# A change to a kernel

A Trainium2 kernel in Tile. Each change is traced through the code before it is run; then its result is given, and at the end why.

## The inputs

From the reference program:

~~~python
D_MODEL = 1024
BATCH = 1
SEQ = 512
DEPTH = 1
MEM_LEN = 256
CONV_W = D_MODEL
CONV_K = 3
SB_HEADS = 8
SB_HEAD_DIM = 128
SB_W = SB_HEADS * SB_HEAD_DIM
Q_BLOCK = 128
X_HEADS = 4
X_HEAD_DIM = D_MODEL // X_HEADS
D_FF = 2816
RMS_EPS = 1e-6
PROJ_SIZES = (CONV_W, CONV_W, CONV_W, SB_W, SB_W, SB_W, D_MODEL, D_MODEL)
kernel_name = 'hybrid_conv_stickbreak_macaron_layer'
_drawn_inputs = setup_inputs
def setup_inputs(seed: int = 0) -> dict:
    key = jax.random.key(seed)
    ks = jax.random.split(key, 21)
    f32 = jnp.float32
    def dense(k, shape):
        return jax.random.normal(k, shape, f32) * (shape[0] ** -0.5)
    def gain(k):
        return 1.0 + 0.01 * jax.random.normal(k, (D_MODEL,), f32)
    return {
        'x': jax.random.normal(ks[0], (BATCH, SEQ, D_MODEL), f32),
        'mem': jax.random.normal(ks[1], (BATCH, MEM_LEN, D_MODEL), f32),
        'g_ffn1': gain(ks[2]),
        'w_ffn1_gu': dense(ks[3], (D_MODEL, 2 * D_FF)),
        'w_ffn1_down': dense(ks[4], (D_FF, D_MODEL)),
        'g_mix': gain(ks[5]),
        'w_in': dense(ks[6], (D_MODEL, sum(PROJ_SIZES))),
        'b_gate': 0.01 * jax.random.normal(ks[7], (2 * D_MODEL,), f32),
        'conv_w': jax.random.normal(ks[8], (CONV_K, CONV_W), f32) * (CONV_K ** -0.5),
        'w_conv_out': dense(ks[9], (CONV_W, D_MODEL)),
        'w_attn_out': dense(ks[10], (SB_W, D_MODEL)),
        'w_o': dense(ks[11], (D_MODEL, D_MODEL)),
        'g_cross': gain(ks[12]),
        'g_mem': gain(ks[13]),
        'w_cq': dense(ks[14], (D_MODEL, D_MODEL)),
        'w_ckv': dense(ks[15], (D_MODEL, 2 * D_MODEL)),
        'w_co': dense(ks[16], (D_MODEL, D_MODEL)),
        'g_ffn2': gain(ks[17]),
        'w_ffn2_gu': dense(ks[18], (D_MODEL, 2 * D_FF)),
        'w_ffn2_down': dense(ks[19], (D_FF, D_MODEL)),
        'g_final': gain(ks[20]),
    }
def setup_inputs(seed=0):
    import zlib
    import numpy as np
    out = dict(_drawn_inputs(seed))
    spreads = {}
    factors = {'g_ffn1': 8.0,
     'g_mix': 6.147,
     'b_gate': 33.378,
     'g_cross': 64.0,
     'g_mem': 64.0,
     'g_ffn2': 64.0,
     'g_final': 34.837}
    for name, (base, spread) in spreads.items():
        noise = np.random.default_rng([zlib.crc32(name.encode()), seed]).standard_normal(out[name].shape)
        drawn = base * np.exp(spread * noise) if base else spread * noise
        out[name] = __import__('jax').numpy.asarray(drawn.astype(out[name].dtype))
    for name, factor in factors.items():
        out[name] = (out[name] * factor).astype(out[name].dtype)
    return out
~~~

## The kernel

This version passes the check below. Parts that the changes do not touch are left out, as marked.

~~~python
from contextlib import ExitStack, contextmanager
import concourse.bass as bass
import concourse.tile as tile
from concourse import mybir
from concourse._compat import with_exitstack
from concourse.masks import make_identity
F32 = mybir.dt.float32
F32R = mybir.dt.float32r
I32 = mybir.dt.int32
AF = mybir.ActivationFunctionType
ALU = mybir.AluOpType
AX = mybir.AxisListType
P = 128
S = 512
D = 1024
KC = D // P
M = 256
FF = 2816
FC = FF // P
HEADS = 8
XH = 4
EPS = 1e-6
G_FFN1, G_MIX, G_CROSS, G_MEM, G_FFN2 = (8 * i for i in range(5))
B_GC, B_GS = 40, 48
CW = 56
NCONST = 80
BLOCKS = tuple((n, min(512, FF - n)) for n in range(0, FF, 512))
def _pairs():
    out = []
    for n, w in BLOCKS:
        c, m = n // P, w // P // 2
        out += [(c + j, c + m + j) for j in range(m)]
    return out
PAIRS = _pairs()
UP = (1, 2, 5, 3, 6, 7, 4)
DOWN = (1, 5, 6, 3, 7, 2, 4)
BANK = {1: "A", 2: "B", 3: "C", 4: "A", 5: "C", 6: "A", 7: "A"}
OPENS = (1, 2, 5)
SIDE = (1, 2, 4, 7, 6, 5, 3)
WIDE = 1408
AHEAD = 2
UNITS_AHEAD, LOADS_AHEAD = 4, 5
@with_exitstack
def layer_kernel(ctx, tc, xt, xr, memt, consts, g_final, w_gu1, w_dn1, w_dt1, w_qk, w_v, w_cx, w_cb, w_gate,
                 w_mix, w_o, w_ck, w_cv, w_cq, w_co, w_gu2, w_dn2, w_dt2, out):
    nc = tc.nc
    cpool = ctx.enter_context(tc.tile_pool(name="cpool", bufs=1))
    spool = ctx.enter_context(tc.tile_pool(name="spool", bufs=4))
    psum = ctx.enter_context(tc.tile_pool(name="psum", bufs=8, space=bass.MemoryType.PSUM))
    dram = ctx.enter_context(tc.tile_pool(name="dram", bufs=1, space=bass.MemoryType.DRAM))
    kept = ctx.enter_context(tc.tile_pool(name="kept", bufs=1))
    KEPT = dict(x1=((P, 1024), 4), whi=((P, 1024), 3), wlo=((P, 1024), 3), E=((P, 4, S), 2), A=((P, S), 8),
                first=((P, 1024), 2))
    pools = {}
    def kept_tile(tag, dt=F32):
        shape, n = KEPT[tag]
        return kept.tile(list(shape), dt, tag=tag, name=nm(tag), bufs=n)
    @contextmanager
    def phase(**bufs):
        with ExitStack() as s:
            for name, n in bufs.items():
                pools[name] = s.enter_context(tc.tile_pool(name=nm(name), bufs=n, reuse_waits="tile"))
            yield
    names = {}
    def nm(base):
        names[base] = names.get(base, 0) + 1
        return f"{base}{names[base]}"
    def act_tile(dt=F32):
        return pools["a"].tile([P, S], dt, tag="a", name=nm("a"))
    def front():
        out = [(kept_tile("A", F32R), kept_tile("A", F32R)) for _ in range(4)]
        for _ in range(2):
            t = kept_tile("E", F32R)
            out += [(t[:, 0, :], t[:, 1, :]), (t[:, 2, :], t[:, 3, :])]
        return out
    def wide_tile(dt=F32):
        return pools["a"].tile([P, WIDE], dt, tag="Z", name=nm("w"), bufs=3)
    def bank(shape=(P, S)):
        return psum.tile(list(shape), F32, tag="ps", name=nm("ps"))
    def zbank():
        return psum.tile([P, S], F32, tag="ps", name=nm("z"))
    cst = cpool.tile([P, NCONST], F32, name="cst")
    def col(base, i):
        return cst[:, base + i:base + i + 1]
    ident = cpool.tile([P, P], F32, name="ident")
    ones = cpool.tile([P, P], F32, name="ones")
    nc.gpsimd.memset(ones, 1.0)
    scratch = spool.tile([P, 1], F32, tag="scratch", name="scratch", bufs=1)
# ... lines 89 to 94 left out
    def dma(out_, in_, queue="sync", **kw):
        engine = getattr(nc, queue)
        if queue in last:
            with tc.issue_after(last[queue].ins):
                last[queue] = engine.dma_start(out=out_, in_=in_, **kw)
        else:
            last[queue] = engine.dma_start(out=out_, in_=in_, **kw)
    def mul(out_, a, b):
        nc.vector.tensor_tensor(out=out_, in0=a, in1=b, op=ALU.mult)
    def split_hi(hi, src, scale=None):
        if scale is None:
            nc.scalar.activation(hi, src, AF.Copy)
        else:
            nc.scalar.activation(hi, src, AF.Copy, scale=scale)
    def split_lo(lo, src, hi, scale=None):
        if scale is None:
            nc.vector.tensor_tensor(out=lo, in0=src, in1=hi.bitcast(F32), op=ALU.subtract)
        else:
            nc.vector.scalar_tensor_tensor(out=lo, in0=src, scalar=scale, in1=hi.bitcast(F32),
                                           op0=ALU.mult, op1=ALU.subtract)
    def split(src, scale=None, room=None):
        hi, lo = room or (act_tile(F32R), act_tile(F32R))
        split_hi(hi, src, scale)
        split_lo(lo, src, hi, scale)
        return hi, lo
    def split_narrow(src, scale=None):
        t = act_tile(F32R)
        hi, lo = t[:, :M], t[:, M:]
        split_hi(hi, src, scale)
        split_lo(lo, src, hi, scale)
        return hi, lo
    def split_some(src, c):
        hi = act_tile(F32R)
        lo = act_tile(F32R)
        split_hi(hi[:, c], src[:, c])
        split_lo(lo[:, c], src[:, c], hi[:, c])
        return hi, lo
    def mm3(ps, wh, wl, xh, xl, first, last, **kw):
        nc.tensor.matmul(ps, wh, xh, start=first, stop=False, **kw)
        nc.tensor.matmul(ps, wh, xl, start=False, stop=False, **kw)
        nc.tensor.matmul(ps, wl, xh, start=False, stop=last, **kw)
    prog = []
    def step(fn, block=None, half=0, width=P):
        prog.append((fn, block, half, width))
# ... lines 139 to 145 left out
        def load():
            block = blocks[len(raws)]
            raws.append([])
            for half in range(2):
                raw = kept_tile("x1")
                dma(raw, block[:, half * 1024:(half + 1) * 1024])
                raws[-1].append(raw)
        def prepare(n):
            _, block, half, width = prog[n]
            at = next(i for i, b in enumerate(blocks) if b is block)
            while len(raws) < min(at + 2, len(blocks)):
                load()
            hi, lo = kept_tile("whi", F32R), kept_tile("wlo", F32R)
            src = raws[at][half]
            split_hi(hi, src)
            split_lo(lo, src, hi)
            parts[n] = tuple(t.rearrange("p (k c) -> p k c", c=width) for t in (hi, lo))
# ... lines 163 to 174 left out
    held = []
    def evacuate(fn):
        if held:
            held.append(fn)
        else:
            fn()
    def hold():
        held.append(None)
    def release():
        fns = held[1:]
        held.clear()
        for fn in fns:
            fn()
    def tile_step(block, half, xs, evac, n=S, k0=0, ktot=KC, box=None):
        box = {} if box is None else box
        def fn(hi, lo):
            nk = hi.shape[1]
            if k0 == 0:
                box["ps"] = bank((P, n))
            ps = box["ps"]
            for k in range(nk):
                mm3(ps, hi[:, k, :], lo[:, k, :], *xs[k0 + k], k0 + k == 0, k0 + k == ktot - 1)
            if k0 + nk == ktot:
                evacuate(lambda: evac(ps))
        step(fn, block, half)
# ... lines 200 to 216 left out
    class Norm:
        def __init__(self, n=S, room=act_tile):
            self.n, self.acc, self.room = n, None, room
        def square(self, h):
            sq = self.room()[:, :self.n]
            nc.scalar.activation(sq, h, AF.Square)
            return sq
        def add(self, h):
            sq = self.square(h)
            if self.acc is None:
                self.acc = sq
            else:
                nc.vector.tensor_tensor(out=self.acc, in0=self.acc, in1=sq, op=ALU.add)
        def reduce(self, last=None):
            nt = self.n // P
            ps = zbank()
            parts = [self.acc] if last is None else [self.acc, last]
            for part in parts:
                for t in range(nt):
                    nc.tensor.matmul(ps[:, t:t + 1], part[:, t * P:(t + 1) * P], ones[:, 0:1],
                                     start=part is self.acc and t == 0, stop=part is parts[-1],
                                     skip_group_check=True)
            self.newton(ps[:, :nt])
        def newton(self, sums):
            nt = self.n // P
            v = spool.tile([P, nt], F32, tag="nv", name=nm("nv"))
            nc.vector.tensor_scalar(out=v, in0=sums, scalar1=1.0 / D, scalar2=EPS, op0=ALU.mult, op1=ALU.add)
            yi = spool.tile([P, nt], I32, tag="nyi", name=nm("nyi"))
            nc.vector.tensor_scalar(out=yi, in0=v.bitcast(I32), scalar1=1, scalar2=None,
                                    op0=ALU.logical_shift_right)
            y0 = spool.tile([P, nt], I32, tag="ny0", name=nm("ny0"))
            nc.vector.tensor_scalar(out=y0, in0=yi, scalar1=-1.0, scalar2=float(0x5F3759DF),
                                    op0=ALU.mult, op1=ALU.add)
            y = y0.bitcast(F32)
            for _ in range(3):
                a = spool.tile([P, nt], F32, tag="na", name=nm("na"))
                nc.vector.scalar_tensor_tensor(out=a, in0=y, scalar=-0.5, in1=y, op0=ALU.mult, op1=ALU.mult)
                b = spool.tile([P, nt], F32, tag="nb", name=nm("nb"))
                nc.vector.tensor_tensor(out=b, in0=a, in1=v, op=ALU.mult)
                y2 = spool.tile([P, nt], F32, tag="ny", name=nm("ny"), bufs=8)
                nc.vector.scalar_tensor_tensor(out=y2, in0=b, scalar=1.5, in1=y, op0=ALU.add, op1=ALU.mult)
                y = y2
            self.cols = y
        def diagonal(self):
            self.dg = act_tile(F32R), act_tile(F32R)
            for t in range(self.n // P):
                hi, lo = (d[:, t * P:(t + 1) * P] for d in self.dg)
                y = self.cols[:, t:t + 1]
                nc.vector.tensor_scalar(out=hi, in0=ident, scalar1=y, scalar2=None, op0=ALU.mult)
                nc.vector.scalar_tensor_tensor(out=lo, in0=ident, scalar=y, in1=hi.bitcast(F32),
                                               op0=ALU.mult, op1=ALU.subtract)
        def spread(self, copy=None):
            ps = zbank()[:, :self.n]
            for i, d in enumerate(self.dg):
                nc.tensor.matmul(ps, ones_r, d[:, :self.n], start=i == 0, stop=i == 1)
            self.row = act_tile()[:, :self.n]
            if copy is None:
                nc.vector.tensor_copy(out=self.row, in_=ps)
            else:
                copy(self.row, ps)
        def spread_and_release(self):
            self.diagonal()
            self.spread()
            release()
    class Unit:
        def __init__(self, fn, need=-1):
            self.fn, self.need, self.parts = fn, need, None
    class Plan:
        def __init__(self):
            self.steps, self.units, self.loads, self.loaded = [], [], [], 0
            self.behind = ()
        def step(self, fn):
            self.steps.append((fn, None))
        def load(self, fn):
            self.loads.append(fn)
            return len(self.loads) - 1
        def unit(self, fn, need):
            self.units.append(Unit(fn, need))
            return self.units[-1]
        def start_loads(self, upto):
            while self.loaded < min(upto, len(self.loads)):
                self.loads[self.loaded]()
                self.loaded += 1
        def run(self):
            made = 0
            place = {id(u): n for n, u in enumerate(self.units)}
            for fn, last in self.steps:
                if last is not None:
                    while made < min(place[id(last)] + 1 + UNITS_AHEAD, len(self.units)):
                        x = self.units[made]
                        self.start_loads(x.need + 1 + (LOADS_AHEAD if x.need > 3 else 2) if x.need >= 0 else 0)
                        x.parts = x.fn()
                        made += 1
                fn()
    class Weights:
        STARTS = {"x1": 0, "x2": 3, "x3": 2}
        def __init__(self, plan, tiles, n, chain, tags):
            self.plan, self.src, self.n, self.t, self.at, self.chain, self.tags = plan, tiles, n, {}, {}, chain, tags
            self.size = [q[0].shape[-1] for q in tiles]
        def load(self, x, u):
            def fn():
                t = weight_tile(self.tags[x] + ("b" if u >= 4 and x != "x2" else ""))[:, :self.size[u]]
                dma(t, self.src[u][self.STARTS[x]], "gpsimd" if place in self.plan.behind else "sync")
                self.t[x, u] = t
            place = self.at[x, u] = self.plan.load(fn)
        EARLY = {1: ("x1", 1), 2: ("x2", None), 5: ("x1", "x3", "x1"), 3: ("x3", 1), 6: ("x1", "x1", "x2"),
                 7: ("x3", None), 4: ("x2", None)}
        LATE = {**EARLY, 2: ("x2", "x2", "x1"), 6: ("x1", None), 4: ("x1", None)}
        DMA_ONLY = {**EARLY, 5: ("x1", 2), 6: ("x1", 3), 4: ("x1", None)}
        def unit(self, i, u):
            tiles = [x for x in self.chain[i] if isinstance(x, str)]
            return self.plan.unit(lambda: self.make(i, u), max(self.at[x, u] for x in tiles))
        def make(self, i, u):
            x, *then = self.chain[i]
            x = self.t[x, u]
            parity["n"] += 1
            hi, lo = (weight_tile(tag + ("" if parity["n"] % 5 < 3 else "b"), F32R) for tag in ("whi", "wlo"))
            m = self.size[u]
            split_hi(hi[:, :m], x)
            split_lo(lo[:, :m], x, hi[:, :m])
            if len(then) == 2:
                src, dst = (self.t[k, u] for k in then)
                nc.vector.tensor_tensor(out=dst, in0=dst, in1=src, op=ALU.add)
            elif then[0] is not None:
                dma(x, self.src[u][then[0]], "gpsimd", accum_op=ALU.add)
            return [(hi[:, j:j + self.n], lo[:, j:j + self.n]) for j in range(0, m, self.n)]
    def mm_strassen(ps, sides, units, first, last, **kw):
        parts = [x for u in units for x in u.parts]
        for k, ((ah, al), (bh, bl)) in enumerate(zip(sides, parts)):
            nc.tensor.matmul(ps, ah, bh, start=first and k == 0, stop=False, **kw)
            nc.tensor.matmul(ps, ah, bl, start=False, stop=False, **kw)
            nc.tensor.matmul(ps, al, bh, start=False, stop=last and k == len(parts) - 1, **kw)
    xbufs = dict(x1b=2, x2=3, x3=4, x3b=2, whib=2, wlob=2)
    parity = {"n": 0}
    def weight_tile(tag, dt=F32):
        if tag in KEPT:
            return kept_tile(tag, dt)
        return pools["w"].tile([P, 1024], dt, tag=tag, name=nm(tag), bufs=xbufs[tag])
    def side_tile(dt=F32R):
        return pools["s"].tile([P, 1024], dt, tag="side", name=nm("s"))
    def up(g, r, w_gu, begin, source, norm):
        plan, parts = Plan(), {}
        plan.behind = (4, 5, 6, 7)
        spilled = dram.tile([P, 7, len(PAIRS), 256], F32, name=nm("spilled"))
        def half(t):
            return t.rearrange("p (k c) -> p k c", c=256)
        box = {}
        def operands():
            x = [kept_tile("E") for _ in range(2)]
            box["s3"], box["s4"] = x[0][:, :, 256:], x[1][:, :, :256]
            for k in range(2):
                src = source[:, 4 * k:4 * k + 4, :] if source is not None else x[k]
                box["a11" if k == 0 else "a12"], box["a21" if k == 0 else "a22"] = src[:, :, :256], src[:, :, 256:]
            return x
        def sum_(key, out_, x, g0, y, op):
            box[key] = out_
            for k in range(4):
                nc.vector.scalar_tensor_tensor(out=out_[:, k], in0=box[x][:, k], scalar=col(g, g0 + k), in1=y[:, k],
                                               op0=ALU.mult, op1=op)
        def make_side(i):
            if i == 5:
                t = half(side_tile(F32))
                for k in range(4):
                    nc.scalar.activation(t[:, k], box["a21"][:, k], AF.Copy, scale=col(g, k))
                sum_("v", half(side_tile(F32)), "a22", 4, t, ALU.subtract)
            elif i == 3:
                sum_("w", half(side_tile(F32)), "a11", 0, box["v"], ALU.add)
                sum_("s4", box["s4"], "a12", 4, box["w"], ALU.subtract)
                nc.gpsimd.tensor_tensor(out=box["s3"], in0=box["a11"], in1=box["a21"], op=ALU.subtract)
            src, gains = {1: ("a11", 0), 2: ("a12", 4), 5: ("v", None), 3: ("s4", None), 6: ("w", None),
                          7: ("s3", 0), 4: ("a22", 4)}[i]
            src = box[src]
            hi, lo = (kept_tile("first", F32R), kept_tile("first", F32R)) if i == 1 else (side_tile(), side_tile())
            parts[i] = hi, lo
            if gains is None:
                sign = -1.0 if i in (3, 6) else None
                split_hi(half(hi), src, sign)
                split_lo(half(lo), src, half(hi), sign)
            else:
                for k in range(4):
                    gain = col(g, gains + k)
                    split_hi(half(hi)[:, k], src[:, k], gain)
                    split_lo(half(lo)[:, k], src[:, k], half(hi)[:, k], gain)
            if i == 3:
                norm()
        def evac_of(n):
            a = {}
            def copy(key, ps, scale=1.0, func=AF.Copy):
                a[key] = kept_tile("A")[:, :n]
                nc.scalar.activation(a[key], ps, func, scale=scale)
            def add(key, ps, op):
                nc.vector.tensor_tensor(out=a[key], in0=a[key], in1=ps, op=op)
            def gate(t):
                nc.vector.scalar_tensor_tensor(out=a["g", t], in0=a["g", t], scalar=r.cols[:, t:t + 1],
                                               in1=a.pop(("u", t)), op0=ALU.mult, op1=ALU.mult)
            def evac(i, t, ps):
                t2 = t + 2
                if i == 1:
                    copy(("g", t), ps)
                elif i == 2:
                    add(("g", t), ps, ALU.add)
                    nc.scalar.activation(a["g", t], a["g", t], AF.Silu, scale=r.cols[:, t:t + 1])
                elif i == 5:
                    copy(("u", t2), ps, -1.0)
                elif i == 3:
                    copy(("u", t), ps, -1.0)
                elif i == 6:
                    add(("u", t), ps, ALU.subtract)
                    gate(t)
                elif i == 7:
                    add(("u", t2), ps, ALU.subtract)
                elif i == 4:
                    copy(("g", t2), ps, r.cols[:, t2:t2 + 1], AF.Silu)
                    gate(t2)
            return a, evac
        def turn(a, j, m, place):
            e = kept_tile("E").rearrange("p k (a c) -> p (k a) c", c=256)
            for c, (chunk, order) in enumerate(((j, (2, 3, 0, 1)), (j + m, (0, 1, 2, 3)))):
                ps = bank()
                for n, t in enumerate(order):
                    nc.tensor.transpose(out=ps[:, n * P:(n + 1) * P], in_=a["g", t][:, chunk * P:(chunk + 1) * P],
                                        identity=ident)
                nc.scalar.activation(e[:, 2 * c:2 * c + 2, :].rearrange("p k c -> p (k c)"), ps, AF.Copy)
            nc.vector.tensor_tensor(out=e[:, 4:7:2, :], in0=e[:, 1:4:2, :],
                                    in1=e[:, 0:1, :].to_broadcast([P, 2, 256]), op=ALU.subtract)
            nc.vector.tensor_tensor(out=e[:, 5, :], in0=e[:, 6, :], in1=e[:, 1, :], op=ALU.add)
            nc.vector.tensor_tensor(out=e[:, 7, :], in0=e[:, 5, :], in1=e[:, 2, :], op=ALU.subtract)
            nc.gpsimd.dma_start(out=spilled[:, :, place, :], in_=e[:, 1:, :])
        place, late, row = 0, None, 0
        for b, (_, n) in enumerate(BLOCKS):
            per = 1024 // n
            units = 4 // per
            w = Weights(plan, [[w_gu[row + q * units + u] for q in range(4)] for u in range(units)], n,
                        Weights.EARLY if b else Weights.DMA_ONLY,
                        dict(x1="x2" if b == 1 else "x1", x2="x2" if b > 1 else "x1", x3="x3"))
            row += 4 * units
            for x in w.STARTS:
                for u in range(units):
                    w.load(x, u)
            a, evac = evac_of(n)
            turns = dict(zip((1, 2), late)) if late is not None else {}
            if b == 0:
                plan.step(lambda: begin(plan, operands()))
            banks = {}
            def product(i, us, t, banks, n, evac):
                opens, name = i in OPENS, (BANK[i], t)
                if opens:
                    banks[name] = bank((P, n))
                ps = banks[name]
                sides = [tuple(x[:, k * 256 + t * P:k * 256 + (t + 1) * P] for x in parts[i]) for k in range(4)]
                mm_strassen(ps, sides, us, opens, True, skip_group_check=not opens)
                evac(i, t, ps)
            for p, i in enumerate(UP):
                if p in turns:
                    plan.step(turns[p])
                if b == 0:
                    plan.unit(lambda i=i: make_side(i), -1)
                us = [w.unit(i, u) for u in range(units)]
                for t in range(2):
                    plan.steps.append((lambda i=i, us=us, t=t, banks=banks, n=n, evac=evac:
                                       product(i, us, t, banks, n, evac), us[-1]))
            m = n // P // 2
            late = [lambda a=a, j=j, m=m, p=place + j: turn(a, j, m, p) for j in range(m)]
            place += m
        for job in late:
            plan.step(job)
        plan.run()
        return spilled
    def down(spilled, res, w_dn, w_dt, before, done, between={}):
        plan, n = Plan(), len(PAIRS)
        tiles = [[w_dn[q * (n // 2) + u] for q in range(4)] for u in range(n // 2)] + [[w_dt[q] for q in range(4)]]
        w = Weights(plan, tiles, 512, Weights.LATE, dict(x1="x3", x2="x2", x3="x1"))
        banks = {}
        def side(i, a, m):
            box = {}
            def load():
                box["raw"] = side_tile(F32)[:, :m * 256]
                dma(box["raw"], spilled[:, SIDE.index(i), a:a + m, :].rearrange("p n c -> p (n c)"))
            def make():
                sign = -1.0 if i == 6 else None
                hi, lo = (side_tile(F32R)[:, :m * 256] for _ in range(2))
                split_hi(hi, box["raw"], sign)
                split_lo(lo, box["raw"], hi, sign)
                return hi, lo
            return plan.unit(make, plan.load(load))
        def evac(i, t, ps):
            t2 = t + 2
            tok, half, f = {1: (t, 0, 0.5), 2: (t, 0, 0.5), 5: (t2, 1, -0.5), 3: (t, 1, -0.5), 6: (t, 1, -0.5),
                            7: (t2, 1, -0.5), 4: (t2, 0, 0.5)}[i]
            o = res(tok, half)
            nc.vector.scalar_tensor_tensor(out=o, in0=ps.rearrange("p (m c) -> p m c", c=P), scalar=f, in1=o,
                                           op0=ALU.mult, op1=ALU.add)
            done(i, t)
        def product(i, sd, us, a, m, t):
            opens, name = i in OPENS, (BANK[i], t)
            if opens and a == 0:
                banks[name] = bank()
            ps = banks[name]
            sides = [tuple(x[:, k * 256 + t * P:k * 256 + (t + 1) * P] for x in sd.parts) for k in range(m)]
            mm_strassen(ps, sides, us, opens and a == 0, a + m == n, skip_group_check=not opens)
            if a + m == n:
                evac(i, t, ps)
        cuts = list(range(0, n, 4))
        order = [(i, a) for i in DOWN[:2] for a in cuts[:-1]] + [(i, cuts[-1]) for i in DOWN[:2]]
        order += [(i, a) for i in DOWN[2:] for a in cuts]
        for place, (i, a) in enumerate(order):
            if place == 0:
                plan.step(before)
            m = min(a + 4, n) - a
            parts = range(a // 2, (a + m + 1) // 2)
            for x, first in (("x1", 1), ("x3", 5), ("x2", 2)):
                if i == first:
                    for u in parts:
                        w.load(x, u)
            sd = side(i, a, m)
            us = [w.unit(i, u) for u in parts]
            for t in range(2):
                plan.steps.append((lambda i=i, sd=sd, us=us, a=a, m=m, t=t: product(i, sd, us, a, m, t), us[-1]))
            if (i, a) in between:
                plan.step(between[i, a])
        plan.run()
    h_all = cpool.tile([P, KC, S // P, P], F32, name="h")
    h = [h_all[:, k].rearrange("p t c -> p (t c)") for k in range(KC)]
    def residual(tok, half):
        return h_all[:, 4 * half:4 * half + 4, tok, :]
    r1, rm = Norm(), Norm()
    xm, room = [None] * KC, []
    def load_x(plan, x):
        def quarter(k, s_):
            dma(x[k][:, :, s_:s_ + 256], xt[4 * k:4 * k + 4, :, s_:s_ + 256].rearrange("k p s -> p k s"))
        dma(cst, consts)
        quarter(0, 0)
        plan.start_loads(2)
        quarter(1, 0)
        plan.start_loads(4)
        quarter(0, 256)
        quarter(1, 256)
    def squares_of(tok, half, sums):
        sq = side_tile(F32)[:, :S]
        nc.scalar.activation(sq.rearrange("p (k c) -> p k c", c=P), residual(tok, half), AF.Square,
                             accum_out=sums[:, 4 * half + tok:4 * half + tok + 1])
    def add_halves(sums, n=4):
        both = spool.tile([P, n], F32, tag="both", name=nm("both"))
        nc.vector.tensor_tensor(out=both, in0=sums[:, :n], in1=sums[:, 4:4 + n], op=ALU.add)
        return both
    def norm1():
        dma(h_all, xr, "gpsimd")
        sums = spool.tile([P, 8], F32, tag="sums1", name="sums0", bufs=2)
        for tok in range(4):
            for half in range(2):
                squares_of(tok, half, sums)
        r1.newton(add_halves(sums))
    turned = {}
    def turn_tokens(ms, ts):
        for m in ms:
            if m not in turned:
                turned[m] = bank()
        for t in ts:
            for m in ms:
                nc.tensor.transpose(out=turned[m][:, t * P:(t + 1) * P], in_=h_all[:, m, t, :], identity=ident)
    def split_turned(ms):
        for m in ms:
            ps = turned.pop(m)
            xm[m] = split(ps, col(G_MIX, m), room[(m + 4) % KC])
            nc.scalar.activation(h[m], ps, AF.Copy)
    with phase(s=12, w=1):
        spilled = up(G_FFN1, r1, w_gu1, load_x, None, norm1)
        sums = spool.tile([P, 8], F32, tag="sums1", name="sums1", bufs=2)
        def squares(i, t):
            part = {2: (t, 0), 3: (t, 1), 7: (t + 2, 1), 4: (t + 2, 0)}.get(i)
            if part is not None:
                squares_of(*part, sums)
        def upper():
            room.extend(front())
            for m in range(4, KC):
                turn_tokens([m], range(4))
                split_turned([m])
        down(spilled, residual, w_dn1, w_dt1, lambda: None, squares,
             {(2, 8): upper, (4, 4): lambda: turn_tokens(range(4), (0, 1))})
        rm.newton(add_halves(sums))
    mixer_pools = phase(a=43, c=1)
    mixer_pools.__enter__()
    fence = pools["c"].tile([P, S], F32, name="fence")
    ceil = pools["c"].tile([P, S], F32, name="ceil")
    ones_r = pools["c"].tile([P, P], F32R, name="ones_r")
    negones = pools["c"].tile([P, P], F32R, name="negones")
    negtri = pools["c"].tile([P, P], F32R, name="negtri")
    nc.vector.tensor_scalar(out=ones_r, in0=ones, scalar1=1.0, scalar2=None, op0=ALU.mult)
    def late_constants():
        nc.gpsimd.memset(fence, 1.0)
        nc.gpsimd.affine_select(out=fence[:, :P], in_=fence[:, :P], pattern=[[1, P]], compare_op=ALU.is_gt,
                                fill=0.0, base=0, channel_multiplier=-1)
        nc.gpsimd.affine_select(out=fence[:, 2 * P:], in_=fence[:, 2 * P:], pattern=[[1, 2 * P]],
                                compare_op=ALU.is_gt, fill=0.0, base=-P, channel_multiplier=-1)
        tri = act_tile()[:, :P]
        nc.gpsimd.affine_select(out=tri, in_=ones, pattern=[[-1, P]], compare_op=ALU.is_ge, fill=0.0,
                                base=0, channel_multiplier=1)
        nc.vector.tensor_scalar(out=negones, in0=ones, scalar1=-1.0, scalar2=None, op0=ALU.mult)
        nc.vector.tensor_scalar(out=negtri, in0=tri, scalar1=-1.0, scalar2=None, op0=ALU.mult)
        nc.vector.tensor_scalar(out=ceil, in0=fence, scalar1=1.0e4, scalar2=-1.0e4, op0=ALU.mult, op1=ALU.add)
    row2 = act_tile()
    qk = {}
    def ev_q(hd, ps):
        f = act_tile()
        nc.vector.scalar_tensor_tensor(out=f, in0=ps, scalar=float(P) ** -0.5, in1=rm.row,
                                       op0=ALU.mult, op1=ALU.mult)
        qk["q", hd] = split(f)
    def ev_k(hd, ps):
        f = act_tile()
        mul(f, ps, rm.row)
        qk["k", hd] = split(f)
    qk_blocks = [w_qk[hd] for hd in range(HEADS)]
    def q_step(hd):
        tile_step(qk_blocks[hd], 0, xm, lambda ps: ev_q(hd, ps))
    def k_step(hd):
        tile_step(qk_blocks[hd], 1, xm, lambda ps: ev_k(hd, ps))
    vs = {}
    def values(half):
        def ev(t, ps):
            vs[half, t] = split(ps, rm.cols[:, t:t + 1])
        rows_steps(w_v[half], xm, 4, ev)
    places = {0: (0, slice(0, S), slice(0, S)), 1: (1, slice(P, S), slice(P, S)),
              2: (2, slice(0, 256), slice(256, S)), 3: (2, slice(256, S), slice(256, S))}
    spans = {0: slice(0, S), 1: slice(P, S), 2: slice(0, S)}
    starts = {0: 0, 1: S, 2: 896}
    regions = {0: slice(0, S), 1: slice(S, 896), 2: slice(896, WIDE)}
    fenced = {0: P, 1: P, 2: S}
    zs, sps, ys, yc = {}, {}, [], []
    def scores(hd):
        qh, ql = qk.pop(("q", hd))
        kh, kl = qk.pop(("k", hd))
        z = zs[hd] = {b: zbank() for b in (2, 1, 0)}
        for j in (3, 2, 1, 0):
            b, c, cq = places[j]
            ck = slice(j * P, (j + 1) * P)
            mm3(z[b][:, c], kh[:, ck], kl[:, ck], qh[:, cq], ql[:, cq], j != 2, True, skip_group_check=j == 2)
        t = wide_tile()
        for b in (2, 1, 0):
            nc.scalar.activation(t[:, regions[b]], z[b][:, spans[b]], AF.Abs)
        nc.scalar.activation(t, t, AF.Exp, scale=-1.0)
        nc.scalar.activation(t, t, AF.Ln, bias=1.0)
        for b in (2, 1, 0):
            tb = t[:, regions[b]]
            nc.vector.scalar_tensor_tensor(out=tb, in0=z[b][:, spans[b]], scalar=0.0, in1=tb,
                                           op0=ALU.max, op1=ALU.add)
            f = fenced[b]
            mul(tb[:, :f], tb[:, :f], fence[:, :f])
        hi, lo = wide_tile(F32R), wide_tile(F32R)
        split_hi(hi, t)
        split_lo(lo, t, hi)
        later = act_tile()
        nc.vector.tensor_tensor(out=later[:, 256:], in0=t[:, 896:1152], in1=t[:, 1152:], op=ALU.add)
        after1 = split_some(later, slice(256, S))
        nc.vector.tensor_tensor(out=later[:, 256:], in0=later[:, 256:], in1=t[:, 640:896], op=ALU.add)
        nc.vector.tensor_copy(out=later[:, P:256], in_=t[:, S:640])
        after0 = split_some(later, slice(P, S))
        sps[hd] = t, (hi, lo), (after0, after1)
    av = {}
    def sticks(hd):
        z = zs.pop(hd)
        t, sp, after = sps.pop(hd)
        for b in (2, 1, 0):
            if b == 2:
                sums = [(slice(256, S), negtri, sp, slice(1152, WIDE)), (slice(0, 256), negones, sp, slice(1152, WIDE)),
                        (slice(0, 256), negtri, sp, slice(896, 1152))]
            else:
                c = slice((b + 1) * P, S)
                sums = [(c, negones, after[b], c), (spans[b], negtri, sp, regions[b])]
            for co, lhs, src, ci in sums:
                for part in range(2):
                    nc.tensor.matmul(z[b][:, co], lhs, src[part][:, ci], start=False,
                                     stop=part == 1 and lhs is negtri, skip_group_check=True)
            f = slice(spans[b].start, spans[b].start + fenced[b])
            nc.vector.tensor_tensor(out=z[b][:, f], in0=z[b][:, f], in1=ceil[:, :fenced[b]], op=ALU.min)
# ... lines 691 to 711 left out
    def ev_cc(ps):
        cv["t"] = act_tile()
        mul(cv["t"], ps, row2)
    def ev_cx(c, ps):
        p = cv["t"]
        mul(p, ps, p)
        s = act_tile()
        nc.vector.tensor_scalar(out=s, in0=p, scalar1=col(CW, 16 + c), scalar2=None, op0=ALU.mult)
        nc.vector.scalar_tensor_tensor(out=s[:, 1:], in0=p[:, :S - 1], scalar=col(CW, 8 + c), in1=s[:, 1:],
                                       op0=ALU.mult, op1=ALU.add)
        nc.vector.scalar_tensor_tensor(out=s[:, 2:], in0=p[:, :S - 2], scalar=col(CW, c), in1=s[:, 2:],
                                       op0=ALU.mult, op1=ALU.add)
        mul(s, s, rm.row)
        cv["s"] = s
    def ev_cb(late, ps):
        s = cv["s"]
        mul(s, ps, s)
        yc.append(s if late else split(s))
    gates = {}
    def ev_gate(m, j, ps, sig=True):
        t = act_tile()
        mul(t, ps, rm.row)
        gates[m, j] = t
        if sig:
            sigmoid(m, j)
    def sigmoid(m, j):
        nc.scalar.activation(gates[m, j], gates[m, j], AF.Sigmoid, bias=col((B_GC, B_GS)[j], m))
    gate_blocks = [w_gate[m] for m in range(KC)]
    def gate_step(m, j, sig=True):
        tile_step(gate_blocks[m], j, xm, lambda ps: ev_gate(m, j, ps, sig))
    LATE = 5
    step(hold)
    first = {}
    def first_part(j, ks, hi=None, lo=None):
        if hi is not None:
            first[j] = bank(), hi, lo
        ps, hi, lo = first[j]
        for k in ks:
            mm3(ps, hi[:, k, :], lo[:, k, :], *xm[k], k == 4, k == 3)
        if ks[0] == 0:
            evacuate(lambda: (ev_q, ev_k)[j](0, ps))
    step(lambda: turn_tokens(range(4), (2,)))
    step(lambda hi, lo: first_part(0, range(4, KC), hi, lo), qk_blocks[0], 0)
    def lower():
        turn_tokens(range(4), (3,))
        split_turned(range(4))
# ... lines 758 to 784 left out
    def split_late(i):
        for lst in (ys, yc):
            t = kept_tile("first", F32R) if i == 0 else None
            lst[i] = split(lst[i], room=None if t is None else (t[:, :S], t[:, S:]))
    for m in range(1, KC):
        gate_step(m, 0)
# ... lines 791 to 794 left out
    def ev_conv_out(m, ps):
        mul(gates[m, 0], gates[m, 0], ps)
    def ev_attn_out(m, ps):
        g, f = gates.pop((m, 1)), gates.pop((m, 0))
        mul(g, g, ps)
        nc.vector.tensor_tensor(out=f, in0=f, in1=g, op=ALU.add)
        mg.append(split(f))
# ... lines 802 to 806 left out
    def after_mixer(m, ps):
        nc.vector.tensor_tensor(out=h[m], in0=ps, in1=h[m], op=ALU.add)
        if not xc:
            room[:] = front()
        xc.append(split(h[m], col(G_CROSS, m), room[m]))
        rc.add(h[m])
    mx, rmem = [], Norm(M)
    def load_mem():
        for half in range(2):
            t = kept_tile("x1").rearrange("p (k c) -> p k c", c=M)
            dma(t, memt[:, half * 1024:(half + 1) * 1024].rearrange("p (k c) -> p k c", c=M))
            mx.append(t)
    def split_mem():
        raw = list(mx)
        mx.clear()
        for k in range(KC):
            t = raw[k // 4][:, k % 4, :]
            mx.append(split_narrow(t, col(G_MEM, k)))
            rmem.add(t)
# ... lines 826 to 838 left out
    def scales():
        rc.reduce()
        for name, f in (("pos", float(M) ** -0.5), ("neg", -float(M) ** -0.5)):
            scl[name] = spool.tile([P, 4], F32, tag=name, name=name, bufs=1)
            nc.vector.tensor_scalar(out=scl[name], in0=rc.cols, scalar1=f, scalar2=None, op0=ALU.mult)
    def ev_ck(ps):
        f = act_tile()[:, :M]
        mul(f, ps, rmem.row)
        kts.append(split_narrow(f))
# ... lines 848 to 856 left out
    def ev_cq(c, ps):
        cq[c] = split(ps)
    cq_blocks = [w_cq[u] for u in range(XH)]
    def cq_steps(hd):
        for j in range(2):
            tile_step(cq_blocks[hd], j, xc, lambda ps, c=2 * hd + j: ev_cq(c, ps))
    def softmax(hd):
        for two in range(2):
            sc = zbank()
            for i in range(2):
                t = 2 * two + i
                tc_ = slice(t * P, (t + 1) * P)
                for c in range(2):
                    qh, ql = cq[2 * hd + c]
                    mm3(sc[:, i * M:(i + 1) * M], qh[:, tc_], ql[:, tc_], *kts[2 * hd + c], c == 0, c == 1)
            mxt = spool.tile([P, 2], F32, tag="mxt", name=nm("mxt"))
            nc.vector.reduce_max(out=mxt, in_=sc.rearrange("p (i m) -> p i m", m=M), axis=AX.X)
            nb = spool.tile([P, 2], F32, tag="nb1", name=nm("nb1"))
            mul(nb, mxt, scl["neg"][:, 2 * two:2 * two + 2])
            e = act_tile()
            sm = spool.tile([P, 2], F32, tag="sm", name=nm("sm"))
            for i in range(2):
                nc.scalar.activation(e[:, i * M:(i + 1) * M], sc[:, i * M:(i + 1) * M], AF.Exp, bias=nb[:, i:i + 1],
                                     scale=scl["pos"][:, 2 * two + i:2 * two + i + 1], accum_out=sm[:, i:i + 1])
            rec = spool.tile([P, 2], F32, tag="rec", name=nm("rec"))
            nc.vector.reciprocal(out=rec, in_=sm)
            for i in range(2):
                half = e[:, i * M:(i + 1) * M]
                nc.vector.tensor_scalar(out=half, in0=half, scalar1=rec[:, i:i + 1], scalar2=None, op0=ALU.mult)
                es[hd, 2 * two + i] = half
    def turn(hd):
        pt = [bank(), bank()]
        for t in range(4):
            for mc in range(2):
                nc.tensor.transpose(out=pt[mc][:, t * P:(t + 1) * P], in_=es[hd, t][:, mc * P:(mc + 1) * P],
                                    identity=ident)
        pts[hd] = [split(ps) for ps in pt]
    def mix(hd):
        for c in range(2):
            po = bank()
            dcol = hd * 2 + c
            vc = slice((dcol % 4) * P, (dcol % 4 + 1) * P)
            for mc in range(2):
                vh, vl = vm[dcol // 4, mc]
                mm3(po, vh[:, vc], vl[:, vc], *pts[hd][mc], mc == 0, mc == 1)
            os_[dcol] = split(po)
    def cross_values(half):
        def ev(t, ps):
            vm[half, t] = split(ps, rmem.cols[:, t:t + 1])
        rows_steps(w_cv[half], mx, 2, ev)
    cq_steps(0)
    cq_steps(1)
    step(lambda: softmax(0))
    cross_values(0)
    step(lambda: turn(0))
    step(lambda: softmax(1))
    cq_steps(2)
    step(lambda: mix(0))
    step(lambda: turn(1))
    step(lambda: softmax(2))
    cq_steps(3)
    step(lambda: mix(1))
    step(lambda: turn(2))
    step(lambda: softmax(3))
    cross_values(1)
    step(lambda: turn(3))
    step(lambda: mix(2))
    step(lambda: mix(3))
    rf = Norm(room=lambda: kept_tile("A"))
    def after_cross(m, ps):
        nc.vector.tensor_tensor(out=h[m], in0=ps, in1=h[m], op=ALU.add)
        rf.add(h[m])
    for i in range(KC // 2):
        block = w_co[i]
        for j in range(2):
            tile_step(block, j, os_, lambda ps, m=2 * i + j: after_cross(m, ps))
    run()
    mixer_pools.__exit__(None, None, None)
    with phase(s=12, w=1):
        spilled = up(G_FFN2, rf, w_gu2, lambda plan, x: None, h_all.rearrange("p k t c -> p k (t c)"), rf.reduce)
        gain = kept_tile("E").rearrange("p k c -> p (k c)")[:, :D]
        nc.sync.dma_start(out=gain, in_=g_final.partition_broadcast(P))
        sums2 = spool.tile([P, 8], F32, name="sums2", bufs=1)
        def turn_back():
            for m in range(KC):
                ps = bank()
                for t in range(4):
                    nc.tensor.transpose(out=ps[:, t * P:(t + 1) * P], in_=h[m][:, t * P:(t + 1) * P],
                                        identity=ident)
                nc.scalar.activation(h[m], ps, AF.Copy)
        def squares2(i, t):
            part = {2: (t, 0), 3: (t, 1), 7: (t + 2, 1), 4: (t + 2, 0)}.get(i)
            if part is not None:
                squares_of(*part, sums2)
            if i in (2, 4):
                finish(part[0])
        def finish(tok):
            ro = Norm(P)
            both = spool.tile([P, 1], F32, tag="both", name=nm("both"))
            nc.vector.tensor_tensor(out=both, in0=sums2[:, tok:tok + 1], in1=sums2[:, 4 + tok:5 + tok], op=ALU.add)
            ro.newton(both)
            for half in (1, 0):
                c = slice(half * 512, (half + 1) * 512)
                o, gh = residual(tok, half), gain[:, c].rearrange("p (k c) -> p k c", c=P)
                if half:
                    mul(o, o, gh)
                    nc.scalar.activation(o, o, AF.Copy, scale=ro.cols)
                else:
                    nc.vector.scalar_tensor_tensor(out=o, in0=o, scalar=ro.cols, in1=gh, op0=ALU.mult,
                                                   op1=ALU.mult)
                nc.sync.dma_start(out=out[tok][:, c].rearrange("p (k c) -> p k c", c=P), in_=o)
        down(spilled, residual, w_dn2, w_dt2, turn_back, squares2)
def _tiles(w):
    import numpy as np
    k, n = w.shape
    return np.ascontiguousarray(
        w.reshape(k // P, P, n // 256, 2, P).transpose(2, 1, 3, 0, 4).reshape(n // 256, P, -1))
def _paired(a, b):
    import numpy as np
    k, n = a.shape
    both = np.stack([w.reshape(k // P, P, n // P, P).transpose(2, 1, 0, 3) for w in (a, b)], axis=2)
    return np.ascontiguousarray(both.reshape(n // P, P, -1))
def _quads(w, k1, k2, n1, n2, two):
    import numpy as np
    out = []
    for ks, (n, m) in ((k1, n1), (k1, n2), (k2, n2), (k2, n1)):
        q = np.stack([w[c * P:(c + 1) * P, n:n + m] for c in ks])
        out.append(q.reshape(len(ks) // two, two, P, m).transpose(0, 2, 1, 3).reshape(-1, P, two * m))
    return np.concatenate(out)
def _up(w):
    import numpy as np
    k1, k2 = range(KC // 2), range(KC // 2, KC)
    return np.concatenate([_quads(w, k1, k2, (n, m), (FF + n, m), 1024 // m) for n, m in BLOCKS])
def _down(w):
    k1, k2 = ([p[i] for p in PAIRS] for i in range(2))
    even = len(PAIRS) // 2 * 2
    return (_quads(w, k1[:even], k2[:even], (0, 512), (512, 512), 2),
            _quads(w, k1[even:], k2[even:], (0, 512), (512, 512), 1))
def _halves(w):
    import numpy as np
    n = w.shape[1] // 512
    return np.ascontiguousarray(w.reshape(2, 4, P, n, 512).transpose(3, 0, 2, 1, 4).reshape(n, 2, P, 2048))
def kernel(**inputs):
    import numpy as np
    import concourse.bacc as bacc
    from concourse.bass_utils import run_bass_kernel_spmd
    i = {k: np.asarray(v) for k, v in inputs.items()}
    cb, cc, cx, q, k, v, gc, gs = (i["w_in"][:, D * n:D * (n + 1)] for n in range(8))
    def chan(a):
        return a.reshape(-1, P).T
    consts = np.concatenate(
        [chan(i[n]) for n in ("g_ffn1", "g_mix", "g_cross", "g_mem", "g_ffn2", "b_gate")]
        + [chan(i["conv_w"])], axis=1)
    dn1, dt1 = _down(i["w_ffn1_down"])
    dn2, dt2 = _down(i["w_ffn2_down"])
    arrays = {
        "xt": i["x"][0].T.reshape(KC, P, S),
        "xr": i["x"][0].reshape(S // P, P, KC, P).transpose(1, 2, 0, 3),
        "memt": i["mem"][0].T.reshape(KC, P, M).transpose(1, 0, 2).reshape(P, KC * M),
        "consts": consts,
        "g_final": i["g_final"].reshape(1, D),
        "w_gu1": _up(i["w_ffn1_gu"]),
        "w_dn1": dn1,
        "w_dt1": dt1,
        "w_qk": _paired(q, k),
        "w_v": _halves(v),
        "w_cx": _paired(cc, cx),
        "w_cb": _tiles(cb),
        "w_gate": _paired(gc, gs),
        "w_mix": _paired(i["w_conv_out"], i["w_attn_out"]),
        "w_o": _tiles(i["w_o"]),
        "w_ck": _tiles(i["w_ckv"][:, :D]),
        "w_cv": _halves(i["w_ckv"][:, D:]),
        "w_cq": _tiles(i["w_cq"]),
        "w_co": _tiles(i["w_co"]),
        "w_gu2": _up(i["w_ffn2_gu"]),
        "w_dn2": dn2,
        "w_dt2": dt2,
    }
    nc = bacc.Bacc("TRN2", target_bir_lowering=False, num_devices=1)
    feed, args = {}, []
    for name, a in arrays.items():
        a = np.ascontiguousarray(a)
        feed[f"in_{name}"] = a
        args.append(nc.dram_tensor(f"in_{name}", a.shape, mybir.dt.from_np(a.dtype), kind="ExternalInput").ap())
    args.append(nc.dram_tensor("out_t", (S // P, P, D), F32, kind="ExternalOutput").ap())
# ... lines 1043 to 1047 left out
~~~

## The check

Each version is built for the chip and then run in the instruction-level simulator with its race detector on. The run must end, and the outputs must be finite and agree with the reference within bounds. A version can fail by a data race, a semaphore race, a deadlock, NaN or inf, wrong values, a read of memory that it has not written, or a refusal by the build. The simulator fills memory that was never written with NaN and refuses most reads of bytes that still belong to an earlier tile. Tile gives a tile its slot at its first write; tiles of one tag take their slots in the order in which the code first writes them, while other ready work may be reordered; a deadlock over slots is found when the kernel is built.

## Change 1, to the kernel above

~~~diff
--- before.py
+++ after.py
@@ -397,7 +397,7 @@
                     gain = col(g, gains + k)
                     split_hi(half(hi)[:, k], src[:, k], gain)
                     split_lo(half(lo)[:, k], src[:, k], half(hi)[:, k], gain)
-            if i == 3:
+            if i == 4:
                 norm()
         def evac_of(n):
             a = {}
@@ -415,13 +415,13 @@
                     copy(("g", t), ps)
                 elif i == 2:
                     add(("g", t), ps, ALU.add)
-                    nc.scalar.activation(a["g", t], a["g", t], AF.Silu, scale=r.cols[:, t:t + 1])
                 elif i == 5:
                     copy(("u", t2), ps, -1.0)
                 elif i == 3:
                     copy(("u", t), ps, -1.0)
                 elif i == 6:
                     add(("u", t), ps, ALU.subtract)
+                    nc.scalar.activation(a["g", t], a["g", t], AF.Silu, scale=r.cols[:, t:t + 1])
                     gate(t)
                 elif i == 7:
                     add(("u", t2), ps, ALU.subtract)
@@ -551,8 +551,8 @@
         plan.start_loads(4)
         quarter(0, 256)
         quarter(1, 256)
-    def squares_of(tok, half, sums):
-        sq = side_tile(F32)[:, :S]
+    def squares_of(tok, half, sums, room):
+        sq = room[:, :S]
         nc.scalar.activation(sq.rearrange("p (k c) -> p k c", c=P), residual(tok, half), AF.Square,
                              accum_out=sums[:, 4 * half + tok:4 * half + tok + 1])
     def add_halves(sums, n=4):
@@ -564,7 +564,7 @@
         sums = spool.tile([P, 8], F32, tag="sums1", name="sums0", bufs=2)
         for tok in range(4):
             for half in range(2):
-                squares_of(tok, half, sums)
+                squares_of(tok, half, sums, weight_tile("wlob"))
         r1.newton(add_halves(sums))
     turned = {}
     def turn_tokens(ms, ts):
@@ -585,7 +585,7 @@
         def squares(i, t):
             part = {2: (t, 0), 3: (t, 1), 7: (t + 2, 1), 4: (t + 2, 0)}.get(i)
             if part is not None:
-                squares_of(*part, sums)
+                squares_of(*part, sums, side_tile(F32))
         def upper():
             room.extend(front())
             for m in range(4, KC):
@@ -947,7 +947,7 @@
         def squares2(i, t):
             part = {2: (t, 0), 3: (t, 1), 7: (t + 2, 1), 4: (t + 2, 0)}.get(i)
             if part is not None:
-                squares_of(*part, sums2)
+                squares_of(*part, sums2, side_tile(F32))
             if i in (2, 4):
                 finish(part[0])
         def finish(tok):
~~~

### Trace

1. The diff, hunk by hunk.
 - `make_side`: `norm()` moves from `i == 3` to `i == 4`. It covers `norm1` (gpsimd DMA into `h_all`, eight squares) and `rf.reduce` (one "ps" bank, the "A" accumulator).
 - `evac`: the in-place Silu of `a["g", t]` with `r.cols` moves from product 2 to product 6, before `gate(t)`.
 - `squares_of` gains `room`. `norm1` passes `weight_tile("wlob")` (pool "w", 2 slots); both `down` callers pass `side_tile(F32)`.

2. Is `r.cols` set in Python before `evac` 6 reads it? In block 0, n=512, `per`=2 and `units`=2, so each product adds three units: a side and two weights. Order 1,2,5,3,6,7,4 puts the sides at 0,3,6,9,12,15,18. The step of product 6 has its last unit at 14, and `run` makes units while `made < 14 + 1 + 4` = 19, so unit 18, side 4, is made before `fn()`. `norm()` thus precedes `product(6, t=0)` by an exact margin. Product 2 (last unit 5) makes only to 9, but its branch no longer reads `r.cols`. Products 7 and 4 and later blocks come after. Closed.

3. Does anything use `a["g", t]` between products 2 and 6? Branches 5 and 3 touch only `u`, and `turn` runs in the next block. At 6 the order is `add(("u", t))`, Silu on ScalarE, `gate(t)` on VectorE, on tracked tiles. The result is still silu(g·r)·u·r. Closed.

4. Side slots: could the later norm exhaust them? Sides 2,5,3,6,7,4 keep 12 tiles for all blocks, with `s=12`. `t`, `v` and `w` are temporary: `w` is last read by the split of side 6, before side 4. A square in a side tile after side 4 would find none free, but `norm1` now takes "wlob". The side sequence is otherwise unchanged, less eight scratch tiles. Closed.

5. Can the wlob squares wait for ever? Parity counts weight units; n%5 of 3 or 4 uses the b tags. By unit 18 parities 1 to 12 are made, so wlob was taken by 3, 4, 8 and 9. Parity 8 is unit 11 (product 3, u1); parity 9 is unit 13 (product 6, u0).
 Product 3's steps are already emitted, and their matmuls need no norm, so parity 8's slot frees. Each square is written by one activation and read by nobody, so all eight can pass through that slot in turn. Parity 9 holds the other until product 6's matmuls, which need bank A and weights but not `r.cols`; only the evacuation needs it. Parity 13 (product 4, u0) takes wlob after the squares. No cycle.

6. Does the `h_all` load close a cycle? `dma(h_all, xr, "gpsimd")` is issued after earlier gpsimd DMAs, among them product 6's `accum_op` (`DMA_ONLY`: `6: ("x1", 3)`). Those wait for the splits of units 13 and 14, parities 9 and 10. Parity 9 needs the wlob slot of product 2; parity 10 needs whi/wlo of parity 5, product 5. None waits for the norm. `h_all` has no earlier user in the first `up` (`source` None). The Trainium skill's DMA page says completion semaphores, not queue order, make a reader safe; the squares read `h_all` through tracked accesses, so each waits for its load. Closed.

7. In the second `up`, `rf.acc` holds an "A" slot longer. Before side 4 is made, the "A" writes are g0, g1, u2, u3, u0, u1: six, plus the accumulator makes seven of eight. The other square tiles end at their adds. g2 and g3 follow at product 4, after `reduce` frees the accumulator and `gate` frees u0 and u1. Closed.

8. Is there a PSUM bank for that `reduce`? A0 and A1 are live; B was evacuated at 2, C at 3. `zbank()` makes three of eight. It opens its own bank, so its `start` clears no other group's bits; the PSUM page limits that clear to one bank. The result lies in "ny" (8 buffers), with no other `newton` during `up`.

9. Are the new operands legal? The wlob tile is [P,1024] F32; `room[:, :S]` rearranges to [P,4,128], matching `residual`. ScalarE writes SBUF, and `accum_out` fills all eight columns. F32 and F32R under one tag have equal size, so space does not grow. All three `squares_of` callers pass `room`.

10. The riskiest access is the wlob scratch beside parity 9's live weights. It closes because product 3's matmuls free one slot without the norm and `product` needs `r.cols` only in `evac(i, t, ps)`. The exact margin in step 2 also holds. No fault remains; the forecast is a pass.

Verdict before the run: it passes the check (chance of passing: 88 in 100).

### Result

The version passed the check.

## Why change 1 passed

A near version deadlocked:

~~~text
DeadlockException: Deadlock detected!
Tile s17_371 (needed by I-372, InstActivation from kernel.py::556) is waiting for a slot of tag 'side' of pool 's1' (bufs=12); all of that tag's slots are held by s10_218, s11_269, s12_270, s13_313, s14_314, s15_359, s16_360, s2_131, s3_132, s6_163, s7_164, s9_217.
Tile x24_533 (needed by I-534, InstDMACopy from kernel.py::99) is waiting for a slot of tag 'x2' of pool 'w1' (bufs=3); all of that tag's slots are held by x21_249, x22_251, x23_497.
Tile whib9_649 (needed by I-651, InstActivation from kernel.py::106) is waiting for a slot of tag 'whib' of pool 'w1' (bufs=2); all of that tag's slots are held by whib7_499, whib8_535.
[cut]
~~~

From that version to this one:

~~~diff
--- before.py
+++ after.py
@@ -552,6 +552,6 @@
         quarter(0, 256)
         quarter(1, 256)
-    def squares_of(tok, half, sums):
-        sq = side_tile(F32)[:, :S]
+    def squares_of(tok, half, sums, room):
+        sq = room[:, :S]
         nc.scalar.activation(sq.rearrange("p (k c) -> p k c", c=P), residual(tok, half), AF.Square,
                              accum_out=sums[:, 4 * half + tok:4 * half + tok + 1])
@@ -565,5 +565,5 @@
         for tok in range(4):
             for half in range(2):
-                squares_of(tok, half, sums)
+                squares_of(tok, half, sums, weight_tile("wlob"))
         r1.newton(add_halves(sums))
     turned = {}
@@ -586,5 +586,5 @@
             part = {2: (t, 0), 3: (t, 1), 7: (t + 2, 1), 4: (t + 2, 0)}.get(i)
             if part is not None:
-                squares_of(*part, sums)
+                squares_of(*part, sums, side_tile(F32))
         def upper():
             room.extend(front())
@@ -948,5 +948,5 @@
             part = {2: (t, 0), 3: (t, 1), 7: (t + 2, 1), 4: (t + 2, 0)}.get(i)
             if part is not None:
-                squares_of(*part, sums2)
+                squares_of(*part, sums2, side_tile(F32))
             if i in (2, 4):
                 finish(part[0])
~~~

The riskiest place is the scratch of the eight squares in `norm1`, now that `norm()` runs when side 4 is made. Sides 2, 5, 3, 6, 7 and 4 each keep a hi and a lo in tag "side": 12 tiles, in a pool of `s=12`, read by `product` in every block.

The near version took each square by `side_tile(F32)`. Its message shows this: s17 waits for a "side" slot, held by s2, s3, s6, s7 and s9 to s16. Recounted from the code, s4 and s5 (`t`, `v`) and s8 (`w`) are the temporaries, so the holders are exactly the six kept pairs, and s17 is the first square: line 556 of the message is the activation in `squares_of`. Every later block reads the pairs again, but in block 0 the evacuations of products 6 and 4 (not their matmuls) need `r.cols`, which needs the squares, so by the code the later blocks cannot finish and no pair is released. The waits on x24 and whib9 are likely consequences.

`squares_of(tok, half, sums, weight_tile("wlob"))` leaves that tag. Of the 2 slots of "wlob", the one used by product 3's second unit is freed by matmuls that need no norm, and the eight unread squares can pass through it. Before the move only six side tiles were kept for good when the squares came.

The rule, that a slot frees only after its tile's last use, is shown by the code and the message. That deadlock arises at build, so nothing reaches a chip.

The trace in hindsight. Steps 4 and 5 decided it: step 4 named the fault of the near version, a square after side 4 finding no free slot among 12, and step 5 followed the replacement through parities 3, 4, 8 and 9. The recount agrees: 14 + 1 + 4 = 19, so unit 18 is made before product 6 runs; six "A" tiles plus the accumulator make seven of eight. The pass settles, for the build and the simulator, the doubts over slots in tags "wlob" and "A", and over `r.cols` being set in time. No step rested on left-out lines.

To carry over. When a change moves scratch writes later in a kernel, count the tiles of their tag that are still kept at the new place. If the scratch goes to another tag, check that one of its slots is released by work that does not need the scratch's result.
